# A change to a kernel

A Trainium2 kernel in raw Bass. Each change is traced through the code before it is run; then its result is given, and at the end why.

## The inputs

From the reference program:

~~~python
D_MODEL = 1024
BATCH = 1
SEQ = 128
DEPTH = 2
DEC_BATCH = 1
DEC_SEQ = 256
PAST_LEN = 128
GRID_W = 64
N_MIXERS = 2
N_CONV_LAYERS = (DEPTH + 1) // 2
N_MLA_LAYERS = DEPTH // 2
N_MOD = 6
CONV_WIDTH = 31
CONV_PAD = CONV_WIDTH // 2
N_HEADS = 16
QK_NOPE_DIM = 128
ROPE_DIM = 64
QK_HEAD_DIM = QK_NOPE_DIM + ROPE_DIM
V_HEAD_DIM = 128
Q_LORA_RANK = 512
KV_LORA_RANK = 256
AXIS_ROPE_DIM = ROPE_DIM // 2
ROPE_BASE = 10000.0
Q_BLOCK = 128
D_FF = 2816
N_EXPERTS = 8
TOP_K = 2
D_FF_EXPERT = 1536
EPS = 1e-6
F32 = jnp.float32
kernel_name = 'hybrid_conv_mla_diffusion_step'
_drawn_inputs = setup_inputs
def setup_inputs(seed: int = 0) -> dict:
    key = jax.random.key(seed)
    ks = iter(jax.random.split(key, 48))
    D = D_MODEL
    NC = N_CONV_LAYERS
    NM = N_MLA_LAYERS
    def w(shape, fan_in, mult=1.0):
        return jax.random.normal(next(ks), shape, F32) * (mult * fan_in ** -0.5)
    def gain(shape):
        return 1.0 + 0.1 * jax.random.normal(next(ks), shape, F32)
    def bias(shape):
        return 0.02 * jax.random.normal(next(ks), shape, F32)
    def nrm(shape):
        return jax.random.normal(next(ks), shape, F32)
    return {
        'x_prompt': nrm((BATCH, SEQ, D)),
        'x_sample': nrm((DEC_BATCH, DEC_SEQ, D)),
        'c': nrm((DEC_BATCH, D)),
        'cache_ckv': nrm((DEC_BATCH, NM, PAST_LEN, KV_LORA_RANK)),
        'cache_krope': nrm((DEC_BATCH, NM, PAST_LEN, ROPE_DIM)),
        'c_ctx': nrm((D,)),
        'ada_w': w((DEPTH, D, N_MOD * D), D, 0.5),
        'ada_b': bias((DEPTH, N_MOD * D)),
        'norm1_g': gain((DEPTH, D)),
        'norm2_g': gain((DEPTH, D)),
        'conv_pw1': w((NC, D, 2 * D), D),
        'conv_dw': w((NC, CONV_WIDTH, D), CONV_WIDTH),
        'conv_dw_b': bias((NC, D)),
        'conv_ln_g': gain((NC, D)),
        'conv_ln_b': bias((NC, D)),
        'conv_pw2': w((NC, D, D), D),
        'ffn_w1': w((NC, D, D_FF), D),
        'ffn_w3': w((NC, D, D_FF), D),
        'ffn_w2': w((NC, D_FF, D), D_FF),
        'mla_wdq': w((NM, D, Q_LORA_RANK), D),
        'mla_q_norm_g': gain((NM, Q_LORA_RANK)),
        'mla_wuq': w((NM, Q_LORA_RANK, N_HEADS * QK_HEAD_DIM), Q_LORA_RANK),
        'mla_wdkv': w((NM, D, KV_LORA_RANK + ROPE_DIM), D),
        'mla_kv_norm_g': gain((NM, KV_LORA_RANK)),
        'mla_wukv': w((NM, KV_LORA_RANK, N_HEADS * (QK_NOPE_DIM + V_HEAD_DIM)), KV_LORA_RANK),
        'mla_q_qk_g': gain((NM, QK_HEAD_DIM)),
        'mla_k_qk_g': gain((NM, QK_HEAD_DIM)),
        'mla_wo': w((NM, N_HEADS * V_HEAD_DIM, D), N_HEADS * V_HEAD_DIM),
        'moe_router': w((NM, D, N_EXPERTS), D),
        'moe_w1': w((NM, N_EXPERTS, D, D_FF_EXPERT), D),
        'moe_w3': w((NM, N_EXPERTS, D, D_FF_EXPERT), D),
        'moe_w2': w((NM, N_EXPERTS, D_FF_EXPERT, D), D_FF_EXPERT),
    }
def setup_inputs(seed=0):
    import zlib
    import numpy as np
    out = dict(_drawn_inputs(seed))
    spreads = {}
    factors = {'cache_ckv': 3.126,
     'cache_krope': 4.005,
     'conv_dw_b': 3.602,
     'conv_ln_b': 5.497,
     'mla_q_norm_g': 5.183,
     'mla_q_qk_g': 4.236,
     'mla_k_qk_g': 7.446}
    for name, (base, spread) in spreads.items():
        noise = np.random.default_rng([zlib.crc32(name.encode()), seed]).standard_normal(out[name].shape)
        drawn = base * np.exp(spread * noise) if base else spread * noise
        out[name] = __import__('jax').numpy.asarray(drawn.astype(out[name].dtype))
    for name, factor in factors.items():
        out[name] = (out[name] * factor).astype(out[name].dtype)
    return out
~~~

## The kernel

This version passes the check below. Parts that the changes do not touch are left out, as marked.

~~~python
import numpy as np
from contextlib import ExitStack
import concourse.bass as bass
from concourse import mybir
F32 = mybir.dt.float32
F32R = mybir.dt.float32r
I32 = mybir.dt.int32
ALU = mybir.AluOpType
ACT = mybir.ActivationFunctionType
AX = mybir.AxisListType.X
ds = bass.ds
P = 128
# ... lines 13 to 17 left out
RAW = 6
# ... lines 19 to 22 left out
def at(v, loop=None, times=1):
# ... lines 24 to 26 left out
        self.eng, self.sem, self.n, self.loop = eng, sem, 0, None
# ... lines 28 to 32 left out
        self.loop, self.first, self.per = (reg, per), self.n, per
    def end(self, turns):
        assert self.n - self.first == self.per, (self.n - self.first, self.per)
        self.loop, self.n = None, self.first + self.per * turns
def hybrid_conv_mla_diffusion_step(nc, d, out):
    DEPTH, D, _ = d["ada_w"].shape
    DK = D // P
    NP_TOK = d["x_prompt"].shape[1]
    NS_TOK = d["x_sample"].shape[1]
    T = NP_TOK + NS_TOK
    TC = T // P
    PAST = d["cache_ckv"].shape[2]
# ... lines 45 to 50 left out
    NF = FF // P
    QLR = d["mla_wdq"].shape[2]
    KVR = d["mla_kv_norm_g"].shape[1]
    QKD = d["mla_q_qk_g"].shape[1]
    RD = QKD - P
# ... lines 56 to 59 left out
    KC = (T + PAST) // P
# ... lines 61 to 68 left out
    GATE2 = PW2 + DK // 2 + 2
    FFN = GATE2 + DK - 2
    WHOLE = 6 * ADA_G
    MLA = FFN + 3 * (NF // 2)
    GRP = MLA + 4
    NPAIR = NH // 2
    MOE = GRP + 3 * NPAIR
    DVE_BLOCKS = 6
# ... lines 77 to 84 left out
    with ctx:
        def sb(name, shape, dt=F32):
            return ctx.enter_context(nc.sbuf_tensor(name, shape, dt))
        def share(name, *groups):
            made, most = [], 0
            for group in groups:
                with ExitStack() as s:
                    made.append([s.enter_context(nc.sbuf_tensor(n, shape, dt)) for n, shape, dt in group])
                most = max(most, sum(-(-int(np.prod(shape[1:])) * 4 // 64) * 16 for _, shape, _ in group))
            sb(name, [P, most])
            return made
# ... lines 96 to 99 left out
        ident = sb("ident", [P, P])
        ones = sb("ones", [P, P])
        vT = sb("vT", [P, 64])
        modv = sb("modv", [P, DEPTH, 2, 4, DK])
        modA = sb("modA", [P, DEPTH, 2, 2, DK])
        st = sb("st", [P, 64])
        nr = sb("nr", [P, 3, 16])
# ... lines 107 to 117 stand in the diff
            "shared12a",
            [("xn", [P, TC, D], F32)],
            [("v", [P, DK, CV], F32)],
            [("k_sb", [P, KC, 2, P], F32), ("v_sb", [P, 2, KC, 2, P], F32)])
        (hf,), (diag,), (yacc,), (cqf, ckv) = share(
            "shared12b",
            [("hf", [P, DK, T], F32)],
            [("diag", [P, DIAGS, P], F32)],
            [("yacc", [P, TC, D], F32)],
            [("cqf", [P, 4, T], F32), ("ckv", [P, KC, KVR + RD], F32)])
# ... lines 128 to 146 left out
        ps = ctx.enter_context(nc.psum_tensor("ps", [P, 8, 512], F32))
# ... lines 148 to 154 left out
        N1G, N2G, DWB, LNG, LNB, QNG, QKG, KKG = 0, 16, 32, 40, 48, 56, 62, 63
# ... lines 156 to 158 left out
        def sem(name):
            if name not in named:
                named[name] = ctx.enter_context(nc.semaphore(name))
            return named[name]
        raw_in = [sem(f"raw_in{i}") for i in range(RAW)]
        hi_made, lo_made = sem("hi_made"), sem("lo_made")
        ada_used, chunk_used = sem("ada_used"), sem("chunk_used")
# ... lines 166 to 179 left out
        def load(sp, s, src, view, loop=None):
# ... lines 181 to 189 left out
        def wait_parts(pe, s, loop=None):
            pe.wait_ge(lo_made, at(split_no(s) + 1, loop))
        def make_hi(act, s, loop=None):
            turns = None if loop is None else (loop[0], loop[1] // RAW * 16)
            act.wait_ge(raw_in[s % RAW], at(16 * (s // RAW + 1), turns))
            free_parts(act, s, loop)
            act.activation(wh[:, split_no(s) % HL, :], raw[:, s % RAW, :], ACT.Copy).then_inc(hi_made, 1)
        def make_lo(eng, s, loop=None):
            eng.wait_ge(hi_made, at(split_no(s) + 1, loop))
            free_parts(eng, s, loop)
            eng.tensor_tensor(wl[:, split_no(s) % HL, :], raw[:, s % RAW, :], wh[:, split_no(s) % HL, :],
                              ALU.subtract).then_inc(lo_made, 1)
        def parts(s, n, k):
            return [t[:, split_no(s) % HL, 0:k * n].rearrange("p (k n) -> p k n", k=k) for t in (wh, wl)]
# ... lines 204 to 207 left out
        def mm3(out_, sh, sl, mh, ml, start, stop):
            nc.tensor.matmul(out_, sh, mh, start=start, stop=False)
            nc.tensor.matmul(out_, sh, ml, start=False, stop=False)
            return nc.tensor.matmul(out_, sl, mh, start=False, stop=stop)
        def rsqrt(step, dst, src, n, shape=None):
            a, b, y = nr[:, 0, 0:n], nr[:, 1, 0:n], nr[:, 2, 0:n]
            dve = nc.vector
            step(dve.tensor_scalar(a, src, EPS, None, ALU.add))
            step(dve.tensor_scalar(nri[:, 0, 0:n], a.bitcast(I32), 1, None, ALU.logical_shift_right))
            step(dve.tensor_scalar(y.bitcast(I32), nri[:, 0, 0:n], -1, MAGIC, ALU.mult, ALU.add))
            for i in range(3):
                step(dve.tensor_tensor(b, y, y, ALU.mult))
                step(dve.scalar_tensor_tensor(out=b, in0=b, scalar=-0.5, in1=a, op0=ALU.mult, op1=ALU.mult))
                step(dve.scalar_tensor_tensor(out=y if i < 2 else dst, in0=b, scalar=1.5, in1=y,
                                              op0=ALU.add, op1=ALU.mult))
# ... lines 223 to 228 stand in the diff
            for c in range(TC):
                act.wait_ge(sem(before_), max(count, c + 1))
                act.activation(xn[:, c, :], x[:, c, :], ACT.Square, scale=D ** -0.5,
# ... lines 232 to 238 stand in the diff
            act.wait_ge(sem("mods"), 8 * layer + 4 * n + 4)
            for j in blocks:
                act.wait_ge(*of_norm(q, "turned", DK, j + 1))
                for cond, a, b in ((1, 0, P), (0, P, T)):
# ... lines 243 to 248 stand in the diff
            dve.sem_inc(sem("rstd"), 1)
            for c in (0, 2):
# ... lines 251 to 257 stand in the diff
                for c in range(TC):
                    last = pe.transpose(ps[:, banks[j], c * P:(c + 1) * P], xn[:, c, j * P:(j + 1) * P], ident[:, :])
                last.then_inc(sem("turned"), 1)
        MLA_BANKS = (6, 7, 0, 1) * 2
# ... lines 262 to 264 left out
        FFN_BANKS = (2, 3, 4, 5) * 2
        MODS_MADE = (4, 6, 8, 12, 14, 16)
        def split_dve(dve, q, made, per):
            for j in range(DK):
                split_block(dve, q, made, per, j)
        def split_block(dve, q, made, per, j):
            dve.wait_ge(sem(made), per * (j + 1))
# ... lines 272 to 284 stand in the diff
            return lambda r: None if g is None else (g, 2 * r)
# ... lines 286 to 382 left out
        def _(pool):
            pool.memset(ident[:, :], 0.0).then_inc(sem("pool_steps"), 1)
            pool.memset(ones[:, :], 1.0).then_inc(sem("ones_made"), 1)
            pool.memset(epsc[:, :], EPS).then_inc(sem("ones_made"), 1)
# ... lines 387 to 395 stand in the diff
                    pool.dma_start(ab[32 * j:32 * j + 2, :, :], b[j].partition_broadcast(2)).then_inc(sem(f"bias_in{layer}"), 16)
            def keep_gate(layer, which):
                q = 3 * layer + 1 + which
                pool.wait_ge(sem("rows_added"), q + 1)
                for i in range(2):
                    j = 2 * which + i
                    pool.dma_start(gates_dram[layer, :, which, i * 512:(i + 1) * 512], ar[32 * j:32 * j + 2, q % 2, :])\
                        .then_inc(sem(f"gate_kept{layer}{which}"), 16)
            def fetch_gate(layer, which):
                pool.wait_ge(sem(f"gate_kept{layer}{which}"), 32)
# ... lines 406 to 412 stand in the diff
            keep_gate(0, 1)
# ... lines 414 to 416 left out
            pool.wait_ge(sem("conv_x"), TC)
# ... lines 418 to 426 left out
            pool.wait_ge(sem("ffn_x"), TC)
# ... lines 428 to 442 left out
            pool.wait_ge(sem("ckv_made"), TC)
            pool.dma_start(out["new_ckv"][0, 0], ckv[:, 0, 0:KVR]).then_inc(sem("kv_out"), 16)
            pool.dma_start(out["new_krope"][0, 0], ckv[:, 0, KVR:KVR + RD]).then_inc(sem("kv_out"), 16)
            pool.wait_ge(sem("kv_out"), 32)
# ... lines 447 to 452 stand in the diff
            pool.dma_start(router[:, :, :], d["moe_router"][0].rearrange("(k p) e -> p k e", p=P)).then_inc(sem("router_in"), 16)
# ... lines 454 to 483 left out
        def _(act):
# ... lines 485 to 499 left out
            def diagonal(n):
# ... lines 501 to 503 left out
# ... lines 504 to 510 stand in the diff
# ... lines 511 to 537 left out
            for j in range(DK):
                act.wait_ge(sem("ln_scaled"), j + 1)
                for a, b, o in ((0, P, 0), (P, T, SV - P)):
                    act.activation(hf[:, j, a:b], v[:, j, a + o:b + o], ACT.Silu, scale=vT[:, LNG + j:LNG + j + 1],
                                   bias=vT[:, LNB + j:LNB + j + 1]).then_inc(sem("ln_done"), 1)
            for q in range(2, DK // 2):
# ... lines 544 to 550 stand in the diff
                    act.wait_ge(sem("ffn_prod"), at(value - 2, loop))
                act.activation(fs[:, b, :], ps[:, 6, 0:T], ACT.Silu).then_inc(sem("ffn_silu"), 1)
# ... lines 553 to 580 left out
            act.wait_ge(sem("gate_kept11"), 32)
# ... lines 582 to 592 stand in the diff
            act.wait_ge(sem("cache_in"), 32)
# ... lines 594 to 607 stand in the diff
                act.activation(cqf[:, k, :], ps[:, k, 0:T], ACT.Copy,
                               scale=vT[:, QNG + k:QNG + k + 1]).then_inc(sem("cq_scaled"), 1)
# ... lines 610 to 617 left out
            def query_squares(n, L):
                act.wait_ge(chunk_used, at(kv_chunk(n) + 2, L(3)))
                act.activation(QB[:, :, :], ps[:, 0:3, 0:384], ACT.Square).then_inc(sem("q_square"), 1)
# ... lines 621 to 623 left out
                               ps[:, 0:3, 0:384], ACT.Copy).then_inc(sem("q_copied"), 1)
            def turned_k(n, L):
                act.wait_ge(sem("k_turned"), at(n + 1, L(1)))
                act.activation(KT[:, :, :], ps[:, 6:8, :], ACT.Copy, scale=vT[:, KKG:KKG + 1]).then_inc(sem("kT_made"), 1)
            def turned_r(n, L):
                act.wait_ge(sem("r_turned"), at(n + 1, L(1)))
                act.activation(KR[:, :], ps[:, 6, :], ACT.Copy).then_inc(sem("rT_made"), 1)
                act.wait_ge(sem("q_summed"), at(n + 1, L(1)))
                act.activation(QB[:, 2, :], ps[:, 7, 0:T], ACT.Copy).then_inc(sem("rT_made"), 1)
            def turned_q(n, L):
                act.wait_ge(sem("q_turned"), at(n + 1, L(1)))
                act.activation(QB[:, 0:2, :], ps[:, 6:8, 0:T], ACT.Copy,
                               scale=vT[:, QKG:QKG + 1]).then_inc(sem("qT_made"), 1)
            def attend(n, i, g=None, more=True):
# ... lines 638 to 660 left out
                if more:
                    turned_k(n + 1, L)
                    make_hi(act, kv_chunk(n + 1) + 4, L(3))
                    turned_r(n + 1, L)
                    turned_q(n + 1, L)
# ... lines 666 to 677 stand in the diff
            attend(NPAIR - 2, 0)
# ... lines 679 to 749 left out
        def _(dve):
# ... lines 751 to 771 left out
                        dve.tensor_copy(shift, t[:, cond, 2 * g:2 * g + 2, :]).then_inc(sem("mods"), 1)
# ... lines 773 to 777 left out
                                                 op0=ALU.add, op1=ALU.mult).then_inc(sem("mods"), 1)
# ... lines 779 to 798 left out
            add_bias(0)
# ... lines 800 to 806 stand in the diff
                if r % 2 == 0 and r > 0:
# ... lines 808 to 844 left out
            make_lo(dve, pw2_chunk(3))
# ... lines 846 to 854 stand in the diff
            modulation(5)
# ... lines 856 to 864 left out
                dve.tensor_tensor(fl[:, b, :], ff[:, b, :], fh[:, b, :], ALU.subtract).then_inc(sem("ffn_lo"), 1)
            up, down = sem("ffn_up"), sem("ffn_down")
# ... lines 867 to 880 left out
            make_lo(dve, FFN + 30)
            make_lo(dve, FFN + 31)
# ... lines 883 to 897 stand in the diff
            def by_half(t):
# ... lines 899 to 907 left out
            def rotate(dst, tmp, src, tab_):
                step(dve.tensor_tensor(dst, src, tab_[:, 0, :, :], ALU.mult))
                a, b, s = by_half(tmp), by_half(src), by_half(tab_[:, 1, :, :])
# ... lines 911 to 918 stand in the diff
            for c in range(TC):
                dve.tensor_tensor(ckv[:, c, 0:KVR], ckv[:, c, 0:KVR], gb[:, 2 * RD:2 * RD + KVR],
                                  ALU.mult).then_inc(sem("ckv_made"), 1)
            dve.wait_ge(sem("ckv_made"), TC)
            dve.wait_ge(sem("cache_in"), 32)
            kr0, kr1 = qr[:, 0, 0:KC, :], qr[:, 1, 0:KC, :]
            rotate(kr0, kr1, ckv[:, :, KVR:KVR + RD], tk)
# ... lines 926 to 941 stand in the diff
                dve.wait_ge(sem("cq_hi"), k + 1)
                dve.tensor_tensor(cqTl[:, k, :], cqf[:, k, :], cqTh[:, k, :], ALU.subtract).then_inc(sem("cq_lo"), 1)
            dve.wait_ge(sem("kr_ready"), 1)
# ... lines 945 to 958 left out
            def query_sums(n, L):
                dve.wait_ge(sem("q_square"), at(n + 1, L(1)))
                dve.tensor_reduce(st[:, 32:38], QB[:, :, :].rearrange("p a b -> p (a b)")
                                  .rearrange("p (c r) -> p c r", r=QKD), AX, ALU.add).then_inc(sem("q_summed"), 1)
            def query_rotation(n, L):
                dve.wait_ge(sem("q_copied"), at(n + 1, L(1)))
                rotate(qr[:, 0, :, :], qr[:, 1, :, :], q_sb[:, :, P:QKD], tq)
                dve.tensor_tensor(qr[:, 0, :, :], qr[:, 0, :, :], qr[:, 1, :, :], ALU.add).then_inc(sem("q_rotated"), 1)
            def query_scale(n, L):
                dve.wait_ge(sem("q_summed"), at(n + 1, L(1)))
                step(dve.tensor_scalar(st[:, 32:38], st[:, 32:38], 1.0 / QKD, None, ALU.mult))
                rsqrt(step, st[:, 32:38], st[:, 32:38], 6)
                dve.tensor_scalar(st[:, 56:62], st[:, 32:38], QKD ** -0.5, None, ALU.mult).then_inc(sem("q_scaled"), 1)
            def attend(n, g=None, more=True):
# ... lines 973 to 983 left out
                dve.wait_ge(sem("q_scaled"), at(n + 1, L(1)))
# ... lines 985 to 1038 left out
                else:
# ... lines 1040 to 1042 left out
                    for c in range(TC):
# ... lines 1044 to 1050 left out
                        dve.tensor_tensor(x[:, c, :], x[:, c, :], yacc[:, c, :], ALU.add).then_inc(sem("mla_x"), 1)
            keys(0, turns())
# ... lines 1053 to 1059 stand in the diff
            dve.wait_ge(sem("yacc_zero"), 1)
            dve.sem_inc(sem("att_y"), 1)
# ... lines 1062 to 1070 left out
            dve.wait_ge(sem("mods"), 16)
# ... lines 1072 to 1238 left out
        def _(pe):
# ... lines 1240 to 1250 left out
            def ada(s, layer, n):
                q, k = 3 * layer + n // DK, n % DK
                pe.wait_ge(raw_in[s % RAW], 16 * (s // RAW + 1))
                for j in range(4):
                    last = pe.matmul(ps[32 * j:32 * j + 32, ADA_BANKS[q][0], :], cst[:, k, :], raw[:, s % RAW, j * 512:(j + 1) * 512],
                                     start=k == 0, stop=k == DK - 1)
                last.then_inc(ada_used, 1)
# ... lines 1258 to 1342 left out
                        pw2_block(q, 1, c, hi, lo).then_inc(sem("pw2_out"), 1)
                    pe.wait_ge(sem("pw2_out"), TC)
# ... lines 1345 to 1347 left out
            pe.wait_ge(sem("mods"), MODS_MADE[4])
# ... lines 1349 to 1357 stand in the diff
                    if not first:
                        pe.wait_ge(sem(name), need)
                    hi, lo = parts(s + i, 256, DK)
                    for k in range(DK):
# ... lines 1362 to 1382 stand in the diff
                wait_parts(pe, s + i)
            for n in range(2 * DK):
                i, k = n % 2, n // 2
                pe.wait_ge(sem("ffn_h_lo"), k + 1)
                hi, lo = parts(s + i, 256, DK)
                last = mm3(ps[:, 6 + i, 0:T], hi[:, k, 0:P], lo[:, k, 0:P], hTh[:, k, :], hTl[:, k, :], k == 0, k == DK - 1)
                if k == DK - 1:
# ... lines 1390 to 1395 stand in the diff
            ffn_down(ffn_chunk(2), 0, 1, down, first=True)
# ... lines 1397 to 1407 left out
            ffn_down(s + 2, 0, 19, down)
# ... lines 1409 to 1417 stand in the diff
                    wait_parts(pe, s)
                    hi, lo = parts(s, width, 4)
                    for kk in range(4):
                        k = 4 * i + kk
                        pe.wait_ge(sem("mla_h_lo"), k + 1)
                        for c in range(TC):
                            last = mm3(ps[:, b + c, 0:width], hTh[:, k, c * P:(c + 1) * P], hTl[:, k, c * P:(c + 1) * P],
                                       hi[:, kk, :], lo[:, kk, :], k == 0, k == DK - 1)
                        if kk == 3:
                            last.then_inc(chunk_used, 1)
# ... lines 1428 to 1440 stand in the diff
                    for c in range(TC):
                        last = pe.transpose(ps[:, k, c * P:(c + 1) * P], xn[:, c, k * P:(k + 1) * P], ident[:, :])
                    last.then_inc(sem("cq_turned"), 1)
            def keys(n, L):
# ... lines 1445 to 1448 left out
                hi, lo = parts(s, 512, 2)
                for c in range(KC):
# ... lines 1451 to 1469 stand in the diff
                for h in range(2):
                    for c in range(KC):
                        last = pe.transpose(ps[:, 6 + h, c * P:(c + 1) * P], k_sb[:, c, h, :], ident[:, :])
                last.then_inc(sem("k_turned"), 1)
            def turn_r(n, L):
                pe.wait_ge(sem("kT_made"), at(n + 1, L(1)))
                for c in range(KC):
                    pe.transpose(ps[:, 6, c * P:(c + 1) * P], krh[:, c, :, :].rearrange("p a b -> p (a b)"), ident[:, :])
                pe.wait_ge(sem("q_rotated"), at(n + 1, L(1)))
                for c in range(TC):
                    last = pe.transpose(ps[:, 7, c * P:(c + 1) * P],
                                        qr[:, 0, 2 * c:2 * c + 2, :].rearrange("p a b -> p (a b)"), ident[:, :])
                last.then_inc(sem("r_turned"), 1)
            def turn_q(n, L):
                pe.wait_ge(sem("rT_made"), at(2 * n + 2, L(2)))
                for h in range(2):
                    for c in range(TC):
                        last = pe.transpose(ps[:, 6 + h, c * P:(c + 1) * P], q_sb[:, 2 * c + h, 0:P], ident[:, :])
                last.then_inc(sem("q_turned"), 1)
            def scores(n, L, after):
                pe.wait_ge(sem("qT_made"), at(n + 1, L(1)))
# ... lines 1491 to 1504 left out
            def attend(n, i, g=None, more=True):
# ... lines 1506 to 1533 left out
                    pe.wait_ge(sem("q_copied"), at(n + 2, L(1)))
                    pe.wait_ge(sem("q_square"), at(n + 2, L(1)))
                pe.wait_ge(sem("oT_lo"), at(2 * n + 2, L(2)))
                hi, lo = parts(s, D, 2)
# ... lines 1538 to 1548 left out
                    scores(n + 1, L, True)
# ... lines 1550 to 1557 stand in the diff
                attend(1, 1, g)
# ... lines 1559 to 1711 left out
~~~

## The check

Each version is built for the chip and then run in the instruction-level simulator with its race detector on. The run must end, and the outputs must be finite and agree with the reference within bounds. A version can fail by a data race, a semaphore race, a deadlock, NaN or inf, wrong values, a read of memory that it has not written, or a refusal by the build. The simulator fills memory that was never written with NaN and refuses most reads of bytes that still belong to an earlier tile.

## Change 1, to the kernel above

~~~diff
--- before.py
+++ after.py
@@ -107,11 +107,11 @@
         nri = sb("nri", [P, 2, 16], I32)
         epsc = sb("epsc", [P, 1])
         gate = sb("gate", [P, 2, D])
-        (hTh, hTl), (cqTh, cqTl, ckTh, ckTl, kr_rot, tq), (xgh, xgl, hgh, hgl, yl) = share(
+        (hTh, hTl), (ckTh, kr_rot, tq, cqTh, ckTl, cqTl), (xgh, xgl, hgh, hgl, yl) = share(
             "shared24",
             [("hTh", [P, DK, T], F32R), ("hTl", [P, DK, T], F32R)],
-            [("cqTh", [P, 4, T], F32R), ("cqTl", [P, 4, T], F32R), ("ckTh", [P, 2, KC * P], F32R),
-             ("ckTl", [P, 2, KC * P], F32R), ("kr_rot", [P, KC, RD], F32), ("tq", [P, 2, 2 * TC, RD], F32)],
+            [("ckTh", [P, 2, KC * P], F32R), ("kr_rot", [P, KC, RD], F32), ("tq", [P, 2, 2 * TC, RD], F32),
+             ("cqTh", [P, 4, T], F32R), ("ckTl", [P, 2, KC * P], F32R), ("cqTl", [P, 4, T], F32R)],
             [("xgh", [P, DK, P], F32R), ("xgl", [P, DK, P], F32R),
              ("hgh", [P, FE // P, P], F32R), ("hgl", [P, FE // P, P], F32R), ("yl", [P, D], F32R)])
         (xn,), (v,), (k_sb, v_sb) = share(
@@ -223,6 +223,8 @@
         RSQRT_STEPS = 12
         NORMS = ("conv", "ffn", "mla", "moe")
         SPLITS = ("conv", "ln", "ffn", "mla")
+        NORMED = {"conv": 0, "ffn": TC, "mla": 2 * TC + 1, "moe": 3 * TC + 2}
+        RSTD = {"conv": 0, "ffn": 1, "mla": 1 + TC, "moe": 1 + 2 * TC}
         def of_norm(q, name, per, value):
             return sem(name), NORMS.index(q) * per + value
         def norm_act(act, q, layer, n, before_, count, banks=(6, 7) * 4, between=None, blocks=range(DK)):
@@ -232,7 +234,7 @@
                                accum_out=st[:, c:c + 1]).then_inc(sem("squares"), 1)
             if between:
                 between()
-            act.wait_ge(*of_norm(q, "rstd", 1, 1))
+            act.wait_ge(sem("rstd"), RSTD[q] + 1)
             act.activation(xn[:, 1, :], x[:, 1, :], ACT.Copy, scale=st[:, 5:6]).then_inc(sem("normed"), 1)
             if layer == n == 0:
                 make_hi(act, PW1)
@@ -243,6 +245,53 @@
                     act.activation(hf[:, j, a:b], ps[:, banks[j], a:b], ACT.Identity,
                                    scale=modA[:, layer, n, cond, j:j + 1],
                                    bias=modv[:, layer, cond, 2 * n, j:j + 1]).then_inc(sem(q + "_modulated"), 1)
+        ROOTED = ("ffn", "mla")
+        def norm_act_rows(act, q, layer, n, before_, banks, between=None):
+            act.activation(st[:, 63:64], epsc[:, 0:1], ACT.Sqrt)
+            for c in range(TC):
+                act.wait_ge(sem(before_), c + 1)
+                act.activation(xn[:, c, :], x[:, c, :], ACT.Square, scale=D ** -0.5,
+                               accum_out=st[:, c:c + 1]).then_inc(sem("squares"), 1)
+                act.wait_ge(*of_norm(q, "squares", TC, c + 1))
+                act.activation(st[:, 20 + c:21 + c], st[:, c:c + 1], ACT.Sqrt, bias=epsc[:, 0:1]).then_inc(sem("rooted"), 1)
+                if c == 1:
+                    act.wait_ge(sem("rstd"), RSTD[q] + 1)
+                    act.activation(xn[:, 0, :], x[:, 0, :], ACT.Copy, scale=st[:, 4:5]).then_inc(sem("normed"), 1)
+            act.wait_ge(sem("rstd"), RSTD[q] + TC)
+            act.activation(xn[:, 2, 512:D], x[:, 2, 512:D], ACT.Copy, scale=st[:, 6:7]).then_inc(sem("normed"), 1)
+            if between:
+                between()
+            act.wait_ge(sem("mods"), 8 * layer + 4 * n + 4)
+            for j in range(DK):
+                act.wait_ge(*of_norm(q, "turned", DK, j + 1))
+                for cond, a, b in ((1, 0, P), (0, P, T)):
+                    act.activation(hf[:, j, a:b], ps[:, banks[j], a:b], ACT.Identity,
+                                   scale=modA[:, layer, n, cond, j:j + 1],
+                                   bias=modv[:, layer, cond, 2 * n, j:j + 1]).then_inc(sem(q + "_modulated"), 1)
+        def norm_dve_rows(dve, step, q, y, ready):
+            def inverse(c):
+                dve.wait_ge(sem("rooted"), ROOTED.index(q) * TC + c + 1)
+                dve.reciprocal(st[:, 4 + c:5 + c], st[:, 20 + c:21 + c]).then_inc(sem("rstd"), 1)
+                dve.wait_ge(sem("rstd"), RSTD[q] + c + 1)
+            for c in range(TC):
+                if c == 2:
+                    inverse(0)
+                ready(c)
+                step(dve.tensor_tensor(xn[:, c, :], y(c), gate[:, 1 if c == 0 else 0, :], ALU.mult))
+                dve.tensor_tensor(x[:, c, :], x[:, c, :], xn[:, c, :], ALU.add).then_inc(sem({"ffn": "conv_x", "mla": "ffn_x"}[q]), 1)
+            dve.wait_ge(sem({"ffn": "conv_x", "mla": "ffn_x"}[q]), TC)
+            inverse(1)
+            dve.tensor_scalar(xn[:, 1, :], x[:, 1, :], st[:, 5:6], None, ALU.mult).then_inc(sem("normed"), 1)
+            inverse(2)
+            dve.tensor_scalar(xn[:, 2, 0:512], x[:, 2, 0:512], st[:, 6:7], None, ALU.mult).then_inc(sem("normed"), 1)
+        def norm_pe_rows(pe, q, banks):
+            pe.wait_ge(sem("normed"), NORMED[q] + 2)
+            for j in range(4):
+                for c in range(2):
+                    pe.transpose(ps[:, banks[j], c * P:(c + 1) * P], xn[:, c, j * P:(j + 1) * P], ident[:, :])
+            pe.wait_ge(sem("normed"), NORMED[q] + 4)
+            for j in range(4):
+                pe.transpose(ps[:, banks[j], 2 * P:3 * P], xn[:, 2, j * P:(j + 1) * P], ident[:, :]).then_inc(sem("turned"), 1)
         def norm_dve(dve, step, q):
             dve.wait_ge(*of_norm(q, "squares", TC, TC))
             rsqrt(step, st[:, 4:4 + TC], st[:, 0:TC], TC)
@@ -251,7 +300,7 @@
                 dve.tensor_scalar(xn[:, c, :], x[:, c, :], st[:, 4 + c:5 + c], None,
                                   ALU.mult).then_inc(sem("normed"), 1)
         def norm_pe(pe, q, banks=(6, 7) * 4, blocks=range(DK)):
-            pe.wait_ge(*of_norm(q, "normed", TC, TC))
+            pe.wait_ge(sem("normed"), NORMED[q] + (TC + 1 if q in ROOTED else TC))
             for j in blocks:
                 if banks[j] in banks[:j]:
                     pe.wait_ge(sem(q + "_modulated"), 2 * (max(i for i in range(j) if banks[i] == banks[j]) + 1))
@@ -272,13 +321,6 @@
             dve.tensor_copy(hTh[:, j, :], hf[:, j, :]).then_inc(sem("h_hi"), 1)
             dve.wait_ge(sem("h_hi"), SPLITS.index(q) * DK + j + 1)
             dve.tensor_tensor(hTl[:, j, :], hf[:, j, :], hTh[:, j, :], ALU.subtract).then_inc(sem(q + "_h_lo"), 1)
-        def residual(dve, step, q, y, ready=None):
-            for c in range(TC):
-                if ready:
-                    ready(c)
-                step(dve.tensor_tensor(xn[:, c, :], y(c), gate[:, 1 if c == 0 else 0, :], ALU.mult))
-                dve.tensor_tensor(x[:, c, :], x[:, c, :], xn[:, c, :], ALU.add).then_inc(sem(q + "_x"), 1)
-            dve.wait_ge(sem(q + "_x"), TC)
         def kv_chunk(n):
             return GRP if n == 0 else GRP + 3 * n - 1
         def turns(g=None):
@@ -387,9 +429,9 @@
             pool.wait_ge(sem("pool_steps"), 1)
             pool.affine_select(out=ident[:, :], in_=ident[:, :], compare_op=ALU.not_equal, fill=1.0, base=0,
                                pattern=[[-1, P]], channel_multiplier=1).then_inc(sem("ident_made"), 1)
-            pool.memset(cst[:, :, :], 0.0).then_inc(sem("cst_zero"), 1)
-            pool.memset(ab[:, :, :], 0.0).then_inc(sem("ab_zero"), 1)
-            pool.memset(u[:, :, :], 0.0).then_inc(sem("u_zero"), 1)
+            pool.memset(cst[:, :, :], 0.0).then_inc(sem("zeroed"), 1)
+            pool.memset(ab[:, :, :], 0.0).then_inc(sem("zeroed"), 1)
+            pool.memset(u[:, :, :], 0.0).then_inc(sem("zeroed"), 1)
             def fetch_bias(layer):
                 b = d["ada_b"][layer].rearrange("(g j n) -> j g n", g=3, j=4)
                 for j in range(4):
@@ -406,7 +448,7 @@
                 for cond in range(2):
                     pool.dma_start(gate[:, cond, :], gates_dram[layer, cond, which].partition_broadcast(P))\
                         .then_inc(sem("gate_in"), 16)
-            pool.wait_ge(sem("ab_zero"), 1)
+            pool.wait_ge(sem("zeroed"), 2)
             fetch_bias(0)
             keep_gate(0, 0)
             fetch_gate(0, 0)
@@ -447,6 +489,7 @@
             pool.wait_ge(sem("ck_lo"), 2)
             pool.wait_ge(sem("cq_lo"), 4)
             pool.wait_ge(sem("kr_ready"), 1)
+            pool.wait_ge(sem("q_scaled"), 1)
             pool.memset(yacc[:, :, :], 0.0).then_inc(sem("yacc_zero"), 1)
             fetch_gate(1, 0)
             pool.wait_ge(sem("att_y"), TC * NPAIR + 1)
@@ -504,7 +547,7 @@
                 act.activation(diag[:, n % DIAGS, :], ident[:, :], ACT.Copy,
                                scale=dwT[:, w * DK + j:w * DK + j + 1]).then_inc(sem("diag_made"), 1)
             act.wait_ge(sem("cond_turned"), 1)
-            act.wait_ge(sem("cst_zero"), 1)
+            act.wait_ge(sem("zeroed"), 1)
             act.activation(cst[:, :, 0:2], ps[:, 7, 0:2 * DK].rearrange("p (s k) -> p k s", k=DK), ACT.Silu).then_inc(sem("cst_made"), 1)
             norm_act(act, "conv", 0, 0, "x_in", 32, CONV_BANKS)
             act.wait_ge(sem("dw_made"), 2)
@@ -544,7 +587,7 @@
                 make_hi(act, pw2_chunk(q))
             for n in range(2):
                 make_hi(act, ffn_chunk(n))
-            norm_act(act, "ffn", 0, 1, "conv_x", 0, FFN_BANKS)
+            norm_act_rows(act, "ffn", 0, 1, "conv_x", FFN_BANKS)
             make_hi(act, ffn_chunk(2))
             def gate_silu(b, value, loop, free=True):
                 if free:
@@ -582,11 +625,13 @@
             for i in range(2):
                 make_hi(act, MLA + i)
             act.wait_ge(sem("tables_blank"), 32 * NT)
-            norm_act(act, "mla", 1, 0, "ffn_x", 0, MLA_BANKS, between=lambda: make_hi(act, MLA + 2))
+            norm_act_rows(act, "mla", 1, 0, "ffn_x", MLA_BANKS, between=lambda: make_hi(act, MLA + 2))
             act.wait_ge(chunk_used, MLA + 2)
             for c in range(TC):
                 act.activation(QB[:, c, 0:KVR], ps[:, 3 + c, 0:KVR], ACT.Square, scale=KVR ** -0.5,
-                               accum_out=st[:, 3 + c:4 + c]).then_inc(sem("ckv_squares"), 1)
+                               accum_out=st[:, 9 + c:10 + c]).then_inc(sem("latent_squares"), 1)
+            act.wait_ge(sem("latent_squares"), TC)
+            act.activation(st[:, 23:26], st[:, 9:12], ACT.Sqrt, bias=epsc[:, 0:1]).then_inc(sem("rooted"), 1)
             make_hi(act, MLA + 3)
             make_hi(act, MLA + 4)
             act.wait_ge(sem("ckv_made"), TC)
@@ -594,14 +639,19 @@
             act.activation(pT[:, 0, 0:KC * RD].rearrange("p (c r) -> p c r", c=KC), ckv[:, :, KVR:KVR + RD], ACT.Square)\
                 .then_inc(sem("kr_square"), 1)
             make_hi(act, MLA + 5)
-            act.wait_ge(chunk_used, MLA + 4)
-            for c in range(TC):
+            def query_latent(c):
+                act.wait_ge(*((sem("cq_out"), c + 1) if c < 2 else (chunk_used, MLA + 4)))
                 act.activation(q_sb[:, 0:3, 0:QKD].rearrange("p a b -> p (a b)")[:, 0:QLR] if c == 0 else KT[:, c - 1, :],
                                ps[:, c, :], ACT.Square, scale=QLR ** -0.5,
-                               accum_out=st[:, c:c + 1]).then_inc(sem("cq_squares"), 1)
-                if c > 0:
-                    act.wait_ge(sem("ck_turned"), c)
-                    act.activation(ckTh[:, c - 1, :], ps[:, 2 + c, :], ACT.Copy).then_inc(sem("ck_hi"), 1)
+                               accum_out=st[:, c:c + 1]).then_inc(sem("latent_squares"), 1)
+                act.wait_ge(sem("latent_squares"), TC + c + 1)
+                act.activation(st[:, 26 + c:27 + c], st[:, c:c + 1], ACT.Sqrt, bias=epsc[:, 0:1]).then_inc(sem("rooted"), 1)
+            query_latent(0)
+            query_latent(1)
+            for k in range(2):
+                act.wait_ge(sem("ck_turned"), k + 1)
+                act.activation(ckTh[:, k, :], ps[:, 3 + k, :], ACT.Copy).then_inc(sem("ck_hi"), 1)
+            query_latent(2)
             make_hi(act, MLA + 6)
             for k in range(4):
                 act.wait_ge(sem("cq_turned"), k + 1)
@@ -666,12 +716,15 @@
                     make_hi(act, kv_chunk(n + 1) + 5, L(3))
             project(0, 0, turns())
             make_hi(act, GRP + 3)
-            query_squares(0, turns())
             query_copy(0, turns())
+            turned_k(0, turns())
+            act.wait_ge(sem("first_turned"), 1)
+            act.activation(KR[:, :], ps[:, 3, :], ACT.Copy).then_inc(sem("rT_made"), 1)
+            act.wait_ge(sem("q_turned"), 1)
+            act.activation(QB[:, 0:2, :], ps[:, 4:6, 0:T], ACT.Copy, scale=vT[:, QKG:QKG + 1]).then_inc(sem("qT_made"), 1)
+            act.wait_ge(sem("r_turned"), 1)
+            act.activation(QB[:, 2, :], ps[:, 7, 0:T], ACT.Copy).then_inc(sem("rT_made"), 1)
             make_hi(act, GRP + 4)
-            turned_k(0, turns())
-            turned_r(0, turns())
-            turned_q(0, turns())
             with act.Fori(0, NPAIR // 2 - 1) as g:
                 attend(0, 0, g)
                 attend(1, 1, g)
@@ -800,7 +853,7 @@
             modulation(0)
             make_lo(dve, PW1)
             split_dve(dve, "conv", "conv_modulated", 2)
-            dve.wait_ge(sem("u_zero"), 1)
+            dve.wait_ge(sem("zeroed"), 3)
             dve.wait_ge(sem("dw_made"), 2)
             done = 0
             for r in range(DK):
@@ -846,9 +899,8 @@
             for n in range(2):
                 make_lo(dve, ffn_chunk(n))
             dve.wait_ge(sem("gate_in"), 32)
-            residual(dve, step, "conv", lambda c: ps[:, 2 * c:2 * c + 2, :].rearrange("p a b -> p (a b)"),
-                     lambda c: dve.wait_ge(sem("pw2_out"), c + 1))
-            norm_dve(dve, step, "ffn")
+            norm_dve_rows(dve, step, "ffn", lambda c: ps[:, 2 * c:2 * c + 2, :].rearrange("p a b -> p (a b)"),
+                          lambda c: dve.wait_ge(sem("pw2_out"), c + 1))
             split_dve(dve, "ffn", "ffn_modulated", 2)
             make_lo(dve, ffn_chunk(2))
             add_bias(5)
@@ -883,15 +935,16 @@
             hidden(0, 21, None, (up, 22), (down, 10))
             make_lo(dve, FFN + 32)
             hidden(1, 22, None, (chunk_used, FFN + 32), None)
-            for i in range(2):
-                make_lo(dve, MLA + i)
+            make_lo(dve, MLA)
             dve.wait_ge(sem("gate_kept10"), 32)
             dve.wait_ge(sem("gate_kept11"), 32)
             dve.wait_ge(sem("gate_in"), 64)
-            residual(dve, step, "ffn", lambda c: ps[:, 2 * c:2 * c + 2, :].rearrange("p a b -> p (a b)"),
-                     lambda c: dve.wait_ge(sem("ffn_out"), c + 1))
-            norm_dve(dve, step, "mla")
-            split_dve(dve, "mla", "mla_modulated", 2)
+            norm_dve_rows(dve, step, "mla", lambda c: ps[:, 2 * c:2 * c + 2, :].rearrange("p a b -> p (a b)"),
+                          lambda c: dve.wait_ge(sem("ffn_out"), c + 1))
+            for j in range(DK):
+                split_block(dve, "mla", "mla_modulated", 2, j)
+                if j == 3:
+                    make_lo(dve, MLA + 1)
             for i in range(2, 4):
                 make_lo(dve, MLA + i)
             dve.wait_ge(sem("tk_in"), 5 * 16)
@@ -911,8 +964,8 @@
                 for h in range(2):
                     step(dve.tensor_tensor(a[h], b[1 - h], s[h], ALU.mult))
             gained(tk, RD, KC)
-            dve.wait_ge(sem("ckv_squares"), TC)
-            rsqrt(step, st[:, 9:12], st[:, 3:6], TC)
+            dve.wait_ge(sem("rooted"), 2 * TC + 1)
+            step(dve.reciprocal(st[:, 9:12], st[:, 23:26]))
             for c in range(TC):
                 step(dve.tensor_copy(ckv[:, c, KVR:KVR + RD], ps[:, 3 + c, KVR:KVR + RD]))
                 step(dve.tensor_scalar(ckv[:, c, 0:KVR], ps[:, 3 + c, 0:KVR], st[:, 9 + c:10 + c], None, ALU.mult))
@@ -926,16 +979,19 @@
             dve.wait_ge(sem("kr_square"), 1)
             step(dve.tensor_reduce(st[:, 12:16], pT[:, 0, 0:KC * RD].rearrange("p (c r) -> p c r", c=KC), AX, ALU.add))
             make_lo(dve, GRP)
-            make_lo(dve, GRP + 1)
-            dve.wait_ge(chunk_used, MLA + 4)
-            dve.tensor_tensor(kr_rot[:, :, :], kr0, kr1, ALU.add).then_inc(sem("kr_ready"), 1)
             for k in range(2):
                 dve.wait_ge(sem("ck_hi"), k + 1)
                 dve.tensor_tensor(ckTl[:, k, :], ps[:, 3 + k, :], ckTh[:, k, :], ALU.subtract).then_inc(sem("ck_lo"), 1)
-            dve.wait_ge(sem("cq_squares"), TC)
-            rsqrt(step, st[:, 6:9], st[:, 0:3], TC)
-            for c in range(TC):
+            def scale_cq(c):
+                dve.wait_ge(sem("rooted"), 2 * TC + 2 + c)
+                step(dve.reciprocal(st[:, 6 + c:7 + c], st[:, 26 + c:27 + c]))
                 dve.tensor_scalar(xn[:, c, 0:QLR], ps[:, c, :], st[:, 6 + c:7 + c], None, ALU.mult).then_inc(sem("cq_made"), 1)
+            scale_cq(0)
+            scale_cq(1)
+            make_lo(dve, GRP + 1)
+            scale_cq(2)
+            dve.wait_ge(chunk_used, MLA + 4)
+            dve.tensor_tensor(kr_rot[:, :, :], kr0, kr1, ALU.add).then_inc(sem("kr_ready"), 1)
             for k in range(4):
                 dve.wait_ge(sem("cq_scaled"), k + 1)
                 dve.tensor_copy(cqTh[:, k, :], cqf[:, k, :]).then_inc(sem("cq_hi"), 1)
@@ -1053,7 +1109,11 @@
             dve.wait_ge(sem("tq_in"), 4 * 16)
             gained(tq, 0, 2 * TC)
             query_rotation(0, turns())
-            query_sums(0, turns())
+            dve.tensor_tensor(pr[:, :, :].rearrange("p a b -> p (a b)")[:, 0:2 * TC * QKD], q_sb[:, :, :].rearrange("p a r -> p (a r)"),
+                              q_sb[:, :, :].rearrange("p a r -> p (a r)"), ALU.mult).then_inc(sem("q_square"), 1)
+            dve.wait_ge(sem("q_square"), 1)
+            dve.tensor_reduce(st[:, 32:38], pr[:, :, :].rearrange("p a b -> p (a b)")[:, 0:2 * TC * QKD]
+                              .rearrange("p (c r) -> p c r", r=QKD), AX, ALU.add).then_inc(sem("q_summed"), 1)
             query_scale(0, turns())
             make_lo(dve, GRP + 2)
             make_lo(dve, GRP + 3)
@@ -1349,9 +1409,7 @@
             pe.wait_ge(sem("conv_x"), 1)
             for k in range(6):
                 ada(GATE2 + k, 1, 2 * DK + k)
-            norm_pe(pe, "ffn", FFN_BANKS, range(4))
-            for k in range(6, DK):
-                ada(GATE2 + k, 1, 2 * DK + k)
+            norm_pe_rows(pe, "ffn", FFN_BANKS)
             def ffn_up(s, sub, silus, prods, ends, first=False, loop=None):
                 for i, (bank, name, need) in enumerate(((6, "ffn_silu", silus), (7, "ffn_prod", prods))):
                     wait_parts(pe, s + i, loop)
@@ -1362,21 +1420,27 @@
                         last = mm3(ps[:, bank, 0:T], hi[:, k, sub * P:(sub + 1) * P], lo[:, k, sub * P:(sub + 1) * P],
                                    hTh[:, k, :], hTl[:, k, :], k == 0, k == DK - 1)
                     last.then_inc(ends, 1)
-            def ffn_down(s, sub, made, ends, first=False, final=False, loop=None):
+            def ffn_down_part(s, sub, c, first=False, final=False):
+                hi, lo = parts(s, D, 2)
+                for h in range(2):
+                    last = mm3(ps[:, 2 * c + h, :], fh[:, sub, c * P:(c + 1) * P], fl[:, sub, c * P:(c + 1) * P],
+                               hi[:, sub, h * 512:(h + 1) * 512], lo[:, sub, h * 512:(h + 1) * 512], first, final)
+                return last
+            def ffn_down(s, sub, made, ends, first=False, loop=None):
                 wait_parts(pe, s, loop)
                 pe.wait_ge(sem("ffn_lo"), made)
-                hi, lo = parts(s, D, 2)
                 for c in range(TC):
-                    for h in range(2):
-                        last = mm3(ps[:, 2 * c + h, :], fh[:, sub, c * P:(c + 1) * P], fl[:, sub, c * P:(c + 1) * P],
-                                   hi[:, sub, h * 512:(h + 1) * 512], lo[:, sub, h * 512:(h + 1) * 512], first, final)
-                    if final:
+                    last = ffn_down_part(s, sub, c, first)
+                last.then_inc(ends, 1)
+            def ffn_down_last(s, mades):
+                wait_parts(pe, s)
+                for c, sub in ((0, 0), (1, 0), (0, 1), (1, 1), (2, 0), (2, 1)):
+                    pe.wait_ge(sem("ffn_lo"), mades[sub])
+                    last = ffn_down_part(s, sub, c, final=sub == 1)
+                    if sub == 1:
                         last.then_inc(sem("ffn_out"), 1)
-                if final:
-                    pe.wait_ge(sem("ffn_out"), TC)
-                    pe.sem_inc(ends, 1)
-                else:
-                    last.then_inc(ends, 1)
+                pe.wait_ge(sem("ffn_out"), TC)
+                pe.sem_inc(chunk_used, 1)
             up, down = sem("ffn_up"), sem("ffn_down")
             s = ffn_chunk(0)
             for i in range(2):
@@ -1390,6 +1454,8 @@
                     last.then_inc(up, 1)
                 if i == 1 and k + 4 < DK:
                     norm_pe(pe, "ffn", FFN_BANKS, (k + 4,))
+                if i == 1 and k in (3, 5):
+                    ada(GATE2 + (k + 9) // 2, 1, 2 * DK + (k + 9) // 2)
             turn_rows(5)
             ffn_up(s, 1, 1, 1, chunk_used)
             pe.wait_ge(sem("mods"), MODS_MADE[5])
@@ -1409,9 +1475,8 @@
             ffn_up(s + 3, 0, 20, 20, up)
             ffn_down(s + 2, 1, 20, chunk_used)
             ffn_up(s + 3, 1, 21, 21, chunk_used)
-            ffn_down(s + 5, 0, 21, down)
-            ffn_down(s + 5, 1, 22, chunk_used, final=True)
-            norm_pe(pe, "mla", MLA_BANKS, range(4))
+            ffn_down_last(s + 5, (21, 22))
+            norm_pe_rows(pe, "mla", MLA_BANKS)
             def latent(n, width, b, also=None):
                 for i in range(2):
                     s = MLA + n + i
@@ -1428,13 +1493,27 @@
                         if also and k + 4 < DK:
                             norm_pe(pe, "mla", MLA_BANKS, (k + 4,))
             latent(0, KVR + RD, 3, also=True)
-            latent(2, QLR, 0)
-            pe.wait_ge(sem("ckv_made"), TC)
-            pe.wait_ge(sem("cache_in"), 32)
-            for k in range(2):
-                for c in range(KC):
-                    last = pe.transpose(ps[:, 3 + k, c * P:(c + 1) * P], ckv[:, c, k * P:(k + 1) * P], ident[:, :])
-                last.then_inc(sem("ck_turned"), 1)
+            wait_parts(pe, MLA + 2)
+            hi, lo = parts(MLA + 2, QLR, 4)
+            for k in range(4):
+                for c in range(TC):
+                    last = mm3(ps[:, c, :], hTh[:, k, c * P:(c + 1) * P], hTl[:, k, c * P:(c + 1) * P], hi[:, k, :], lo[:, k, :],
+                               k == 0, False)
+            last.then_inc(chunk_used, 1)
+            wait_parts(pe, MLA + 3)
+            hi, lo = parts(MLA + 3, QLR, 4)
+            for c in range(TC):
+                for k in range(4):
+                    last = mm3(ps[:, c, :], hTh[:, 4 + k, c * P:(c + 1) * P], hTl[:, 4 + k, c * P:(c + 1) * P], hi[:, k, :], lo[:, k, :],
+                               False, k == 3)
+                last.then_inc(sem("cq_out") if c < 2 else chunk_used, 1)
+                if c == 1:
+                    pe.wait_ge(sem("ckv_made"), TC)
+                    pe.wait_ge(sem("cache_in"), 32)
+                    for k in range(2):
+                        for b in range(KC):
+                            turned = pe.transpose(ps[:, 3 + k, b * P:(b + 1) * P], ckv[:, b, k * P:(k + 1) * P], ident[:, :])
+                        turned.then_inc(sem("ck_turned"), 1)
             def turn_cq():
                 pe.wait_ge(sem("cq_made"), TC)
                 for k in range(4):
@@ -1451,19 +1530,21 @@
                     for k in range(2):
                         last = mm3(ps[:, 4 + c, :], ckTh[:, k, c * P:(c + 1) * P], ckTl[:, k, c * P:(c + 1) * P],
                                    hi[:, k, :], lo[:, k, :], k == 0, k == 1)
-                    if n == 0 and L(1) is None and c == 2:
+                    if n == 0 and L(1) is None and c == 1:
                         turn_cq()
                 last.then_inc(chunk_used, 1)
             def queries(n, L):
                 s = kv_chunk(n) + 1
                 wait_parts(pe, s, L(3))
                 hi, lo = parts(s, 384, 4)
-                if n == 0 and L(1) is None:
-                    pe.wait_ge(sem("cq_lo"), 4)
-                for c in range(TC):
-                    for k in range(4):
-                        last = mm3(ps[:, c, 0:384], cqTh[:, k, c * P:(c + 1) * P], cqTl[:, k, c * P:(c + 1) * P],
-                                   hi[:, k, :], lo[:, k, :], k == 0, k == 3)
+                static = n == 0 and L(1) is None
+                if static:
+                    pe.wait_ge(sem("cq_scaled"), TC)
+                for c, k in ((c, k) for k in range(4) for c in range(TC)) if static else ((c, k) for c in range(TC) for k in range(4)):
+                    if static:
+                        pe.wait_ge(sem("cq_lo"), k + 1)
+                    last = mm3(ps[:, c, 0:384], cqTh[:, k, c * P:(c + 1) * P], cqTl[:, k, c * P:(c + 1) * P],
+                               hi[:, k, :], lo[:, k, :], k == 0, k == 3)
                 last.then_inc(chunk_used, 1)
             def turn_k(n, L):
                 pe.wait_ge(sem("k_scaled"), at(n + 1, L(1)))
@@ -1550,8 +1631,20 @@
             keys(0, turns())
             queries(0, turns())
             turn_k(0, turns())
-            turn_r(0, turns())
-            turn_q(0, turns())
+            for c in range(KC):
+                last = pe.transpose(ps[:, 3, c * P:(c + 1) * P], krh[:, c, :, :].rearrange("p a b -> p (a b)"), ident[:, :])
+            last.then_inc(sem("first_turned"), 1)
+            pe.wait_ge(sem("q_copied"), 1)
+            for h in range(2):
+                for c in range(TC):
+                    last = pe.transpose(ps[:, 4 + h, c * P:(c + 1) * P], q_sb[:, 2 * c + h, 0:P], ident[:, :])
+            last.then_inc(sem("q_turned"), 1)
+            pe.wait_ge(sem("kT_made"), 1)
+            pe.wait_ge(sem("q_rotated"), 1)
+            for c in range(TC):
+                last = pe.transpose(ps[:, 7, c * P:(c + 1) * P], qr[:, 0, 2 * c:2 * c + 2, :].rearrange("p a b -> p (a b)"), ident[:, :])
+            last.then_inc(sem("r_turned"), 1)
+            pe.wait_ge(sem("rT_made"), 2)
             scores(0, turns(), False)
             with pe.Fori(0, NPAIR // 2 - 1) as g:
                 attend(0, 0, g)
~~~

### Trace

1. Hunks in order.
- `shared24`: second group reordered to ckTh, kr_rot, tq, cqTh, ckTl, cqTl over hTh/hTl.
- `NORMED`/`RSTD` tables; `norm_act` waits on `RSTD`.
- `norm_act_rows`, `norm_dve_rows`, `norm_pe_rows`: xn, x, st[0:7], st[20:23], st[63], hf; sems rooted, rstd, normed, turned.
- `norm_pe` count changed; `residual` removed.
- Pool: three zero sems become `zeroed`; yacc memset also waits q_scaled.
- ACT: ffn/mla norms by rows; latent roots in st[23:29]; static first-pair turns from banks 3, 4, 5, 7.
- DVE: row norms, MLA+1 split moved, reciprocals, `scale_cq`, first q squares in pr.
- PE: last two `ada(GATE2..)` moved, `ffn_down_last`, latent(2) unrolled, turn_cq at c == 1, k-outer static queries, static turns.

2. Layout, T=384, KC=4, DK=8. hTh is bytes 0–12K, hTl 12–24K, 1.5K per k block. New: ckTh 0–4K, kr_rot 4–5K, tq 5–8K, cqTh 8–14K, ckTl 14–18K, cqTl 18–24K. Total 24K as before. Does ACT's early `ckTh[:, k, :]` or DVE's ckTl hit blocks PE still reads for c=2? That group reads hTh[4..7] (6–12K) and hTl[4..7] (18–24K); ckTh covers hTh[0..2], ckTl covers hTl[1..3]. Those were last read by the earlier PE instructions, before `turned.then_inc(sem("ck_turned"), 1)`. MATMULs complete in program order, as the TensorE page states. kr_rot waits for `chunk_used, MLA + 4`; cqTh follows cq_made of c=2, hence the same count. The tq load's wait is left out; its old place 21–24K held hTl[6..7], read to the same last matmul.

3. Row norm values, ffn. rstd: conv gives 1, rows give 2, 3, 4; mla 5, 6, 7; moe 8, matching `RSTD` 0, 1, 4, 7 plus 1. normed: conv 3, ffn 4 (total 7), mla 4 (total 11), matching 0, 3, 7, 11. rooted: ffn 1..3, mla 4..6, kv 7, cq 8..10, matching `2 * TC + 1` and `2 * TC + 2 + c`. squares: ffn needs 4..6, mla 7..9.

4. Can `normed >= NORMED + 2` be met by the wrong two of four increments? ACT gives A0 (row 0) and A2; DVE gives D1 and D2. D2 follows `inverse(2)`, which waits for the third rooted; ACT, strict FIFO, issues that after A0. A2 waits for `RSTD[q] + TC`, raised by DVE after D1. So A0 and D1 are always the first pair, and no other pair can meet the wait.

5. Deadlock in the rows? DVE does rows 0, 1, then `inverse(0)` waits rooted 1, needing only conv_x 1. ACT at c=1 needs conv_x 2, already raised, then rstd from `inverse(0)`. ACT c=2 needs conv_x 3, raised before `inverse(1)`. It drains. Mla is alike with ffn_x.

6. xn hazards: ACT's Square into xn[c] waits for the residual row's add, which read xn[c]. DVE's write of xn[1] follows rooted 2, after the Square of that row was waited on through squares. xn[2] halves are disjoint and follow rooted 3 and rstd 3. Every reciprocal is followed by `dve.wait_ge(sem("rstd"), RSTD[q] + c + 1)` before use.

7. PSUM in `norm_pe_rows`: ffn writes banks 2..5 while DVE reads 4, 5 for c=2? D1 comes after `dve.wait_ge(..., TC)`, so all residual reads have ended. For mla, banks 6, 7, 0, 1: row 0's read has ended likewise. turned rises once per j on the second pass, so 4 here and 4 from `norm_pe`.

8. epsc on ACT: pool writes it before the `zeroed` memset of cst, and ACT waited for `zeroed` 1. Each Q7 core finishes its share in order, so that completion covers epsc. `zeroed` counts 1, 2, 3 follow cst, ab, u in order on one engine.

9. Moved ada: (3+9)//2 = 6 and (5+9)//2 = 7, so all eight k run before `turn_rows(5)`. Their bank cannot be 6 or 7: in the old order the loop's first matmuls there would wipe the sum before add_bias(5), which sits after the split. Blocks' turning uses 2..5 in the same span, with the earlier sum live there too. So the bank is apart. Raw slots of GATE2+6, +7 need only GATE2+0, +1 used. No cycle.

10. `ffn_down_last`: 11 sub-0 down calls become 10 increments of down; `hidden(0, 21, ..., (down, 10))` needs 10, the call for 19. Each bank gets sub 0 then sub 1, stop on sub 1, no start. ffn_out rises in order c=0, 1, 2. chunk_used still gets one.

11. MLA+1 made after block 3: PE needs parts of MLA and h_lo 1..4 first, then MLA+1; DVE reaches it without PE's later half. lo_made order stays MLA, MLA+1, MLA+2.

12. Latents: st[9:12] is summed by ACT, rooted to st[23:26], then overwritten by DVE after rooted 7. cq c=0, 1 are released by cq_out while PE writes other banks. DVE reads ps[c] after ACT's root, so ACT's Square has left that bank. ck turns in 3, 4 follow ckv_made. ACT then DVE take bank 3+k in turn through ck_hi. DVE's `make_lo(GRP + 1)` has its hi part before query_latent; `scale_cq(2)` waits on nothing from keys, so turn_cq at c == 1 is reached.

13. Static queries: `cq_scaled` 3 frees banks 0..2; bank 3 is freed by cq_lo 4, before the krh turn into bank 3. The k-outer order keeps three groups in three separate banks. Does krh exist then? Its writer is left out; turn_k waits k_scaled, and the old kT_made wait added only ACT's order to that.

14. Banks 4, 5 for q: held keys and values. PE waits `q_copied` 1, which ACT issues after project(0, 0). Bank 7 waits kT_made and q_rotated. ACT reads 3, then 4–5, then 7, and `rT_made` 2 covers all before scores. PE's order first_turned, q_turned, kT_made wait fits ACT's turned_k first.

15. q_square now rises once on DVE, later on ACT. Could ACT's count 2 come first? query_squares(1) needs queries(1), which needs the low part of GRP+3, made by DVE after `query_scale(0, ...)`. So DVE's increment is first. pr's shape is left out; 6·192 = 1152 elements are taken. QB is no longer occupied by squares, so dropping the q_summed wait for QB[2] is sound. Pool's q_scaled wait precedes yacc_zero, which DVE awaits after raising q_scaled: no cycle.

16. Weighing: counts, banks and overlays all close on printed lines. The riskiest access is ACT's early write of ckTh over hTh while PE still runs c=2, closed by the byte layout and ck_turned. Remaining doubt lies in unseen lines: pr, krh, and other users of removed names. The forecast is a pass.

Verdict before the run: it passes the check (chance of passing: 80 in 100).

### Result

The version passed the check. It also gave the right result on a Trainium2 chip.

## Why change 1 passed

A near version failed with a data race:

~~~text
PsumBankConflict: PSUM bank conflict (core 0): PE WRITE(ps) and the earlier Activation READ(ps) both use PSUM bank 1, partitions 0-31, and nothing orders them: the earlier instruction is Activation instruction #268 and engine PE is only synchronized with Activation instructions through #267.
Prior Instruction I-1560 : ACT Activation wait:S[cq_turned]>=2 out=[dt.float32@cqf_set+384:[[1536, 128], [1, 384]]] in=[dt.float32@ps_set+512:[[4096, 128], [1, 384]], 0, dt.float32@vT_set+57:[[64, 128], [1, 1]], 0] func=ActivationFunctionType.Copy  update:S[cq_scaled]++1
[cut]
~~~

From that version to this one:

~~~diff
--- before.py
+++ after.py
@@ -1539,4 +1539,6 @@
                 hi, lo = parts(s, 384, 4)
                 static = n == 0 and L(1) is None
+                if static:
+                    pe.wait_ge(sem("cq_scaled"), TC)
                 for c, k in ((c, k) for k in range(4) for c in range(TC)) if static else ((c, k) for c in range(TC) for k in range(4)):
                     if static:
~~~

The riskiest place is the first pair's query projection. `turn_cq` puts three transposes in each of banks 0 to 3, and ACT reads bank k out with `act.activation(cqf[:, k, :], ps[:, k, 0:T]`, raising `cq_scaled`. The earlier kernel waited `cq_lo` 4 before any query matmul, which implies all four reads. The change runs k outermost and, inside the loop, waits only `cq_lo` k + 1. At k = 0 the loop over c already writes banks 0, 1 and 2, while `cq_lo` 1 proves only ACT's first read.

The near version stops exactly there: PE's write to bank 1 against the Activation with `update:S[cq_scaled]++1`, waiting `S[cq_turned]>=2`. PE was synchronized through #267; the reader is #268. Bank 2 had the same gap (not run).

The two added lines, `if static:` and `pe.wait_ge(sem("cq_scaled"), TC)`, require three reads, those of banks 0 to 2. Bank 3 is next written by the `krh` transposes, after the k = 3 trip's `cq_lo` 4, which follows the fourth `cq_scaled`.

The rule comes from the PSUM skill page: two engines may not touch one bank and quadrant at once. The message agrees.

The trace in hindsight. Step 13 decided it: "`cq_scaled` 3 frees banks 0..2; bank 3 is freed by cq_lo 4" names the exact wait and recounts correctly.

Step 6, "Every reciprocal is followed by" the `rstd` wait, is false beyond the row norms: the four static latent reciprocals (one for ckv, three in `scale_cq`) use `step(...)`, whose body is left out.

Left-out lines carried part of steps 2 (the `tq` load), 9 (`ADA_BANKS`), 12 (`free_parts`), 13 (`krh`'s writer), 14 (`project`) and 15 (`pr`'s shape), so step 16's "all close on printed lines" claims too much. The pass settles, for the simulator, that these hold; the chip's right result is one separate observation.

To carry over. When a loop over PSUM banks is reordered so that its first trip writes several banks, check that the wait before that trip covers the last read of every one of them, not only of the operand it needs first.
